# A change to a kernel

A Trainium2 kernel in raw Bass. Each change is traced through the code before it is run; then its result is given, and at the end why.

## The inputs

From the reference program:

~~~python
D_MODEL = 1024
BATCH = 1
SEQ = 512
DEPTH = 1
DEC_BATCH = 8
DEC_SEQ = 4
PAST_LEN = 4096
PAGE_SIZE = 128
W_MIX = 512
N_BRANCH = 4
RG_BLOCKS = 8
RG_BLOCK = W_MIX // RG_BLOCKS
RG_CONV = 4
RG_C = 8.0
CONF_CONV = 31
POOL_WINDOWS = (2, 4, 8, 16)
POOL_GROUPS = len(POOL_WINDOWS)
POOL_GW = W_MIX // POOL_GROUPS
POOL_BUF = max(POOL_WINDOWS) - 1
SC_CONV = 3
D_FF = -(-8 * D_MODEL // (3 * 256)) * 256
IN_COLS = 8 * W_MIX + N_BRANCH * D_MODEL
ALPHA = (2 * DEPTH) ** 0.25
BETA = (8 * DEPTH) ** -0.25
LN_EPS = 1e-5
kernel_name = "hybrid_rglru_conformer_pool_shortconv_decode_step"
~~~

The reference program's inputs, by name, type and shape:

~~~text
x_prompt: float32 [1, 512, 1024]
x_sample: float32 [8, 4, 1024]
state_rglru_h: float32 [1, 8, 512]
state_rglru_conv: float32 [1, 8, 3, 512]
state_conformer_conv: float32 [1, 8, 30, 512]
state_pool: float32 [1, 8, 15, 512]
state_shortconv: float32 [1, 8, 2, 512]
w_in: float32 [1, 1024, 8192]
rg_conv_w: float32 [1, 4, 512]
rg_conv_b: float32 [1, 512]
rg_w_a: float32 [1, 8, 64, 64]
rg_b_a: float32 [1, 512]
rg_w_x: float32 [1, 8, 64, 64]
rg_b_x: float32 [1, 512]
rg_lambda: float32 [1, 512]
cf_conv_w: float32 [1, 31, 512]
cf_conv_b: float32 [1, 512]
cf_ln_g: float32 [1, 512]
cf_ln_b: float32 [1, 512]
pool_w: float32 [1, 4, 128, 128]
pool_scale: float32 [1, 512]
sc_conv_w: float32 [1, 3, 512]
w_branch: float32 [1, 4, 512, 1024]
w_out: float32 [1, 1024, 1024]
ln1_g: float32 [1, 1024]
ln1_b: float32 [1, 1024]
w_ff_gate: float32 [1, 1024, 2816]
w_ff_up: float32 [1, 1024, 2816]
w_ff_down: float32 [1, 2816, 1024]
ln2_g: float32 [1, 1024]
ln2_b: float32 [1, 1024]
~~~

## The kernel

This version passes the check below. Parts that the changes do not touch are left out, as marked.

~~~python
from contextlib import ExitStack
import concourse.bass as bass
from concourse import mybir
F32 = mybir.dt.float32
F32R = mybir.dt.float32r
ALU = mybir.AluOpType
ACT = mybir.ActivationFunctionType
ds = bass.ds
P = 128
D = 1024
W = 512
SEQ = 512
B, T = 8, 4
NT = SEQ + B * T
HALF = NT // 2
FF = 2816
KD, KW, KF = D // P, W // P, FF // P
RING = 4
# ... lines 19 to 23 left out
GATE_COL = 8 * W
BRANCH_ORDER = (3, 2, 0, 1)
U_MIX = KW * 8
U_OUT = U_MIX + 4 * 2 * KD
# ... lines 28 to 30 left out
U_QUAD = U_MIX + 32
# ... lines 32 to 46 left out
class Chain:
# ... lines 48 to 50 left out
    def link(self, ins):
        ins.then_inc(self.sem, 1)
# ... lines 53 to 56 left out
    def enter(self, i, per):
        self.start += self.local if isinstance(self.base, int) else 0
# ... lines 59 to 66 left out
def build(nc, i_, o_):
    with ExitStack() as ctx:
        def sem(name):
            return ctx.enter_context(nc.semaphore(name))
        CH = NT * 4
# ... lines 72 to 90 left out
        raw = [new(f"raw{s}", [P, 8, P], F32) for s in range(RING)]
        w_hi = [new(f"w_hi{s}", [P, 8, P], F32R) for s in range(RING)]
        w_lo = [new(f"w_lo{s}", [P, 8, P], F32R) for s in range(RING)]
        at_f = take(KD * CH)
        at_s = take(4 * CH)
        ident = new("ident", [P, P], F32)
# ... lines 97 to 105 left out
        bn_mv = new("bn_mv", [P, SEQ // P + 1, 2], F32)
        bn_rs = new("bn_rs", [P, SEQ // P + 1, 2], F32)
# ... lines 108 to 110 left out
        S = [at(f"scr{j}", [P, NT], F32, at_s + j * CH) for j in range(4)]
# ... lines 112 to 128 left out
        b_std = at("b_std", [P, NT], F32, at_v)
        b_mean = at("b_mean", [P, NT], F32, at_u + 4 * CH)
        b_tmp = at("b_tmp", [P, NT], F32, at_s + 2 * CH)
# ... lines 132 to 160 left out
        h_rows = at("h_rows", [1 + B, W], F32, at_u + 4 * CH)
# ... lines 162 to 200 left out
        def nth(q, d, per=1):
            return q * per + d if isinstance(q, int) else q[0] * (2 * per) + (q[1] * per + d)
        def has(q, back):
            return not isinstance(q, int) or q >= back
        def landed(q):
            half = q // 2 if isinstance(q, int) else q[0] + q[1] // 2
            return half * 16 + 16 * (LANDED_Q + 1)
        def hidden(q):
            return q + 2 if isinstance(q, int) else q[0] * 2 + (q[1] + 2)
# ... lines 210 to 212 left out
        misc_tok = at("misc_tok", [M_ROWS, W], F32, at_i + 4 * D)
        conf_tok = at("conf_tok", [120, 2, W], F32, at_i + 4 * D + 4 * W)
        pool_tok = at("pool_tok", [120, W], F32, at_i + 4 * D + 12 * W)
        ln_tok = at("ln_tok", [32, P], F32, at_i + 4 * D + 16 * W)
        sm_raw = at("sm_raw", [P, 12, P], F32, at_i + 4 * D + 16 * W + 4 * P)
        assert at_i + 4 * D + 16 * W + 4 * P + 48 * P <= at_y + 6 * KW * CH
# ... lines 219 to 237 left out
        aux = ctx.enter_context(nc.psum_tensor("aux", [P, 4, 512], F32))
# ... lines 239 to 275 left out
        w_hi_ready, w_lo_ready = sem("w_hi_ready"), sem("w_lo_ready")
        first_landed, first_hi_ready, first_lo_ready = map(
            sem, ("first_landed", "first_hi_ready", "first_lo_ready"))
        unit_done = sem("unit_done")
# ... lines 280 to 284 left out
        dve = sem("dve_steps")
# ... lines 286 to 294 left out
        bsq_ready, bvar_ready, bstd_ready, bnorm_ready, bsig_ready = map(
            sem, ("bsq_ready", "bvar_ready", "bstd_ready", "bnorm_ready", "bsig_ready"))
# ... lines 297 to 330 left out
        bn_var, bn_std, bn_scale = sem("bn_var"), sem("bn_std"), sem("bn_scale")
# ... lines 332 to 350 left out
        def _(sp):
            nc.disable_value_cache = True
            def unit(u, s, src):
                if not (isinstance(u, int) and u < RING):
                    sp.wait_ge(w_lo_ready, u - (RING - 1))
                sp.dma_start(raw[s][:, 0:src.shape[1], :], src).then_inc(raw_landed[s], 16)
            def in_col(idx, c):
                return w_in[:, :, ds(IN_ORDER[idx] * W + c * P, P)]
            sp.dma_start(xs_tok[:, :], x_s).then_inc(x_landed[4], 16)
            for j in range(SEQ // P):
                sp.dma_start(x_tok[:, j, :], x_p[:, j, :]).then_inc(x_landed[j], 16)
                if j < 2:
                    half = slice(j * (KD // 2), (j + 1) * (KD // 2))
                    sp.dma_start(raw[0][:, half, :], in_col(0, 0)[:, half, :])\
# ... lines 365 to 398 left out
            with sp.Fori(1, KW - 1 + 1) as c_1:
# ... lines 400 to 414 left out
            def bring_back(j, part):
                if part == 0:
                    sp.wait_ge(unit_done, U_MIX + 16)
# ... lines 418 to 426 left out
            for k in range(32):
                q, i, mm = k // 16, k % 16 // 4, k % 4 // 2
                cols = (gate_cols, branch_cols)[k % 2](BRANCH_ORDER[q], i, mm)
                unit(U_MIX + k, k % RING, cols)
# ... lines 431 to 447 left out
            for g in range(GATE_QUADS):
                q, i, u = 2 + g // 4, g % 4, U_QUAD + 4 * g
# ... lines 450 to 462 left out
            with sp.Fori(1, KD // RING + 1) as i_1:
# ... lines 464 to 469 left out
            for q in range(2):
                sp.wait_ge(w_lo_ready, U_FF + 2 * q + 2)
                for j, w in enumerate((w_g, w_u)):
                    sp.dma_start(raw[2 * q + j][:, :, :], w[:, :, (q + 2) * P:(q + 3) * P])\
                      .then_inc(raw_landed[2 * q + j], 16)
            with sp.Fori(1, QUADS // 2) as i:
                for p in range(2):
                    sp.wait_ge(right_lo_ready, i * 2 + (p - 1))
                    for j, w in enumerate((w_g, w_u)):
                        sp.dma_start(raw[2 * p + j][:, :, :], w[:, :, ds(i * (2 * P) + (p + 2) * P, P)])\
# ... lines 480 to 506 left out
        def _(pool):
            pool.memset(ident[:, :], 0.0).then_inc(consts, 1)
            pool.wait_ge(consts, 1)
            pool.affine_select(out=ident[:, :], in_=ident[:, :], compare_op=ALU.not_equal, fill=1.0,
# ... lines 511 to 518 left out
            pool.memset(bn_mv[:, :, :], 1.0).then_inc(bn_zero, 1)
# ... lines 520 to 524 left out
            def lo(u, s, n):
                pool.wait_ge(w_hi_ready, u + 1)
                pool.tensor_tensor(w_lo[s][:, 0:n, :], raw[s][:, 0:n, :], w_hi[s][:, 0:n, :].bitcast(F32),
                                   ALU.subtract).then_inc(w_lo_ready, 1)
            first = slice(0, KD // 2)
            pool.wait_ge(first_hi_ready, 1)
            pool.tensor_tensor(w_lo[0][:, first, :], raw[0][:, first, :], w_hi[0][:, first, :].bitcast(F32),
                               ALU.subtract).then_inc(first_lo_ready, 1)
            rest = slice(KD // 2, KD)
            pool.wait_ge(w_hi_ready, 1)
            pool.tensor_tensor(w_lo[0][:, rest, :], raw[0][:, rest, :], w_hi[0][:, rest, :].bitcast(F32),
                               ALU.subtract).then_inc(w_lo_ready, 1)
            pool.wait_ge(w_lo_ready, 2)
            for u in range(2, RING):
                lo(u, u, 8)
# ... lines 540 to 565 left out
                pool.tensor_tensor(steps(m[:, SEQ:NT]), steps(m[:, SEQ:NT]), sa(cin_pad, PAD_C, PAD_C),
                                   ALU.subtract).then_inc(cin_used, 1)
                pool.wait_ge(cin_used, c + 2)
                after(link(pool.tensor_copy(Y_C[:, c, :], m[:, 0:NT])))
                pool.tensor_tensor(Y_C[:, c + KW, :], m[:, 0:NT], Y_C[:, c, :].bitcast(F32), ALU.subtract)\
                    .then_inc(yc_made, 1)
                pool.wait_ge(yc_made, c + 1)
            for c in range(KW):
                for j in range(8):
                    u = RING + 8 * c + j
                    lo(u, u % RING, 8 if u < U_MIX else (8, KW)[u % 2])
                    if c == 0 and j == 2:
                        pool.wait_ge(sm_hi_ready, 1)
                        pool.tensor_tensor(sm_lo[:, :, :], sm_raw[:, :, :], sm_hi[:, :, :].bitcast(F32),
                                           ALU.subtract).then_inc(sm_lo_ready, 1)
                    if j == 5:
                        window_step(c, 0)
                        if c >= 1:
                            window_step(c, 1)
                    if j == 6:
                        for step in range(2, c + 1):
                            window_step(c, step)
                    if j == 7:
                        window_mean(c)
            for u in range(RING):
                lo(U_MIX + RING + u, u, (8, KW)[u % 2])
            pool.wait_ge(bsq_ready, 1)
            after(link(pool.tensor_tensor(bsq[:, 0, :], bsq[:, 0, :], bsq[:, 1, :], ALU.add)))
            link(pool.tensor_tensor(bsq[:, 0, :], bsq[:, 0, :], bsq[:, 2, :], ALU.add))
            after(link(pool.tensor_tensor(bsq[:, 1, :], bconv[:, 0, :], bconv[:, 1, :], ALU.add)))
# ... lines 596 to 605 stand in the diff
                pool.tensor_tensor(dst[:, :, :], raw[s][:, :, :], src_hi[:, :, :].bitcast(F32),
                                   ALU.subtract).then_inc(w_lo_ready, 1)
            def x1_lo(h, k):
                cols = slice(h * HALF, (h + 1) * HALF)
                pool.wait_ge(x1_hi_ready, h * KD + k + 1)
                pool.tensor_tensor(x_lo[:, k, cols], merged[:, k, cols], x_hi[:, k, cols].bitcast(F32),
                                   ALU.subtract).then_inc(x1_lo_ready, 1)
            for u in range(RING):
                lo(U_OUT + u, u, 8)
            for m in range(RING):
                lo_to(U_OUT + RING + m, wx_lo[m], wx_hi[m], m)
            lo(U_FF, 0, 8)
            lo(U_FF + 1, 1, 8)
            for k in range(KD):
                x1_lo(0, k)
                if k % 4 == 3:
                    lo(U_FF + 2 + k // 4, 2 + k // 4, 8)
            for k in range(KD // 2):
                x1_lo(1, k)
            with pool.Fori(0, KD // 4) as i:
                for j in range(12):
                    lo(i * 12 + (U_DOWN + j), j % RING, DOWN_SPLIT[j % 3])
            pool.wait_ge(row_vecs, 32)
            for n, (j, cols) in enumerate(((3, slice(0, D)), (2, slice(D // 2, D)), (1, slice(D // 2, D)))):
                t = r_tok[:, j, cols]
                pool.wait_ge(row_normed, n + 1)
                pool.tensor_tensor(t, t, g_row[:, cols], ALU.mult).then_inc(pool_rows, 1)
                pool.wait_ge(pool_rows, 2 * n + 1)
                pool.tensor_tensor(t, t, b_row[:, cols], ALU.add).then_inc(pool_rows, 1)
        @block.scalar
        def _(act):
            def hi(u, s):
                count = (u // RING) * 16 + 16 if isinstance(u, int) else u_quot(u, s)
                if isinstance(u, int) and u >= U_DOWN:
                    count += QUADS // 2 * 16
                act.wait_ge(raw_landed[s], count)
                act.activation(w_hi[s][:, :, :], raw[s][:, :, :], ACT.Copy).then_inc(w_hi_ready, 1)
# ... lines 643 to 683 left out
            act.activation(w_hi[0][:, 0:KD // 2, :], raw[0][:, 0:KD // 2, :], ACT.Copy).then_inc(first_hi_ready, 1)
# ... lines 685 to 689 left out
            act.wait_ge(w_hi_ready, 1)
# ... lines 691 to 705 left out
            act.activation(bn_rs[:, 0:1, 0:1], ones[:, 0:1], ACT.Copy).then_inc(tails_taken, 1)
# ... lines 707 to 710 left out
            def pack_tails(c):
                act.wait_ge(cin_used, c + 2)
                act.wait_ge(ax_used, c + 2)
                for (buf, w, n0, n1) in ((glu_pad, PAD_B, 0, 240), (cin_pad, PAD_C, 240, 360),
                                         (ax_pad, PAD_A, 360, 384), (dch_pad, PAD_D, 384, 400)):
                    ins = act.activation(steps(packed[:, n0:n1]), sa(buf, w, T, w), ACT.Copy)
                ins.then_inc(rows_packed, 1)
# ... lines 718 to 733 left out
            with act.Fori(0, KW - 1) as c:
# ... lines 735 to 766 left out
            def g_high(j):
                act.wait_ge(g_made_ready, j + 1)
                act.activation(g_made_hi[j][:, :, :], g_made[j][:, :, :], ACT.Copy).then_inc(g_hi_ready, 1)
            def gt_high(g, j):
                act.wait_ge((gt1_ready, gt2_ready, gt4_ready)[j], g + 1)
                if not (isinstance(g, int) and g == 0):
# ... lines 773 to 782 left out
            def gate_quad(q, i, last=False):
                u, g = i * 4 + (U_MIX + 16 * q), quad_of(q, i)
                first = isinstance(g, int) and g == 0
# ... lines 786 to 822 left out
            def pairs(q, i, tails=False, jobs=False, to_quads=False):
                u = i * 4 + (U_MIX + 16 * q)
# ... lines 825 to 827 left out
                    act.wait_ge(unit_done, u + 3)
                    act.activation(halves(sig[1][:, :]), slot(0), ACT.Sigmoid).then_inc(tile_out[0], 1)
                    for j in range(2):
                        gt_high(0, j)
                    act.wait_ge(gt3_ready, 1)
                    used(u + 1, 1)
                    hi(u + 2 + RING, 2)
                    used(u + 3, 3)
                    return
                if tails:
                    pack_tails(KW - 1)
                gate(u, 0, 0)
                if jobs:
                    side(4 * (i - 1))
                if q == 0 and i == 3:
                    g_high(3)
                used(u + 1, 1)
                if jobs:
                    side(4 * (i - 1) + 1)
                if tails:
                    store_tails(KW - 1)
                if q == 0 and i == 2:
                    act.wait_ge(bvar_ready, 1)
                    act.activation(b_std[:, :], b_std[:, :], ACT.Sqrt).then_inc(bstd_ready, 1)
                if q == 1 and isinstance(i, int):
                    for c in range(KW):
                        branch_gate(c)
                gate(u + 2, 2, 1)
                if q == 1 and isinstance(i, int):
                    act.wait_ge(sqrt_ready, 2)
# ... lines 858 to 870 stand in the diff
            pairs(0, 0, tails=True)
            act.wait_ge(tile_out[1], U_MIX // 2 + 2)
            act.activation(bsq[:, :, :], bconv[:, :, :], ACT.Square).then_inc(bsq_ready, 1)
            act.wait_ge(tails_stored, 1 + 9 * 16 * KW)
            act.activation(agate[:, :, :], agate[:, :, :], ACT.Gelu_apprx_tanh).then_inc(gelu_ready, 1)
            for i in range(1, KD // 2):
                pairs(0, i, jobs=True)
            act.wait_ge(th_ready, KW)
            for j in (2, 3):
                act.wait_ge(spilled[j], 2 * 16)
            for c0, c1 in ((0, 1), (1, KW)):
                act.activation(sq_th[:, c0:c1, :], th[:, c0:c1, :], ACT.Sqrt, bias=1e-30).then_inc(sqrt_ready, 1)
            pairs(1, 0)
            with act.Fori(1, KD // 2 - 1) as i:
                pairs(1, i)
            pairs(1, KD // 2 - 1, to_quads=True)
            for i in range(KD // 2):
                gate_quad(2, i)
            act.wait_ge(h_turned, 1)
            act.activation(h_rows[:, :], aux[0:1 + B, 0, :], ACT.Copy).then_inc(h_copied, 1)
            with act.Fori(0, 3) as i:
                gate_quad(3, i)
            gate_quad(3, 3, last=True)
            def square(h, m):
                act.wait_ge(r_ready, h * KD + m + 1)
                part = merged[:, m, h * HALF:(h + 1) * HALF]
                if m == 0:
                    if h == 1:
                        act.wait_ge(acc_ready, 1)
                        act.wait_ge(sq_summed, KD - 2)
# ... lines 901 to 924 left out
            for m in range(KD):
                if m < RING:
                    act.wait_ge(raw_landed[m], ((U_OUT + RING) // RING) * 16 + 16)
                    act.wait_ge(unit_done, U_OUT)
                    act.activation(wx_hi[m][:, :, :], raw[m][:, :, :], ACT.Copy).then_inc(w_hi_ready, 1)
# ... lines 930 to 949 left out
            def left_high(q, p):
# ... lines 951 to 955 left out
                act.activation(w_hi[2 * p][:, :, :], raw[2 * p][:, :, :], ACT.Copy).then_inc(left_hi_ready, 1)
            def right_high(q, p):
# ... lines 958 to 962 left out
                act.activation(w_hi[2 * p + 1][:, :, :], raw[2 * p + 1][:, :, :], ACT.Copy)\
# ... lines 964 to 1021 left out
            with act.Fori(1, QUADS // 2 - 1) as i:
# ... lines 1023 to 1065 left out
            act.activation(bn_rs[:, 0:1, 0:1], bn_mv[:, 0:1, 1:2], ACT.Sqrt, bias=EPS)
# ... lines 1067 to 1071 left out
            for n, (j0, j1, c0, c1) in enumerate(LAST):
                act.wait_ge(rows_turned, KD + n)
                ins = act.activation(r_tok[:, j0:j0 + 2, D - P:D],
                                     aux[:, 1 - n, 0:2 * P].rearrange("p (j n) -> p j n", j=2), ACT.Copy)
                if n == 0:
                    ins = act.activation(rs_tok[:, D - P:D], aux[0:B * T, 1, 2 * P:3 * P], ACT.Copy)
                ins.then_inc(rows_out, 1)
                act.wait_ge(bn_var, n + 1)
                act.activation(bn_rs[:, j0:j1, 0:1], bn_mv[:, j0:j1, 1:2], ACT.Sqrt, bias=EPS).then_inc(bn_std, 1)
                act.wait_ge(bn_scale, n + 1)
                for j, c in (((3, 0), (2, D // 2)), ((1, D // 2),))[n]:
                    t = r_tok[:, j, c:D]
                    act.activation(t, t, ACT.Identity, scale=bn_rs[:, j, 0:1], bias=bn_rs[:, j, 1:2])\
                       .then_inc(row_normed, 1)
        @block.tensor
        def _(pe):
# ... lines 1088 to 1095 left out
            def unit(u, s, xs, ps_slot, first=True, last=True, n0=0, ready=None):
                pe.wait_ge(w_lo_ready, u + 1)
                n = len(xs)
                for k, (xh, xl) in enumerate(xs):
                    if ready:
                        pe.wait_ge(ready, n0 + k + 1)
                    for j, (w, x) in enumerate(((w_lo, xh), (w_hi, xl), (w_hi, xh))):
                        for h in range(2):
                            ps = slot(ps_slot) if isinstance(ps_slot, int) else ps_slot
# ... lines 1105 to 1110 left out
            for _ in range(8):
                pe.transpose(aux[:, 1, 0:P], ident[:, :], ident[:, :])
            pe.wait_ge(x_landed[4], 16)
            for k in range(KD):
                mm = pe.transpose(aux[:, 3, k * 32:k * 32 + 32], xs_tok[:, k * P:k * P + P],
                                  ident[0:32, 0:32])
            mm.then_inc(turned, 1)
            for _ in range(6):
                pe.transpose(aux[:, 1, 0:P], ident[:, :], ident[:, :])
            def turn_x(j):
                pe.wait_ge(x_landed[j], 16)
                h, n = j // 2, j % 2 * P
                for k in range(KD):
                    if j == 2 and k == KD - 2:
                        pe.wait_ge(x_lo_ready, 1)
                    mm = pe.transpose(turned_rows(h, k // 2)[:, k % 2, n:n + P], x_tok[:, j, k * P:k * P + P],
                                      ident[:, :])
                    if n and k % 2:
                        mm.then_inc(turned, 1)
            def first_unit(h, chunks):
                bank, cols = ((main[:, 0, 0:SPLIT], slice(0, SPLIT)),
                              (main[:, 1, 0:NT - SPLIT], slice(SPLIT, NT)))[h]
                for k in chunks:
                    pe.wait_ge(x_lo_ready, 4 * h + k // 2 + 2)
                    pe.wait_ge(*((first_lo_ready, 1) if k < KD // 2 else (w_lo_ready, 1)))
                    for t, (w, x) in enumerate(((w_lo, x_hi), (w_hi, x_lo), (w_hi, x_hi))):
                        mm = pe.matmul(bank, w[0][:, k, :], x[:, k, cols], start=(k == 0 and t == 0),
                                       stop=(k == KD - 1 and t == 2))
                return mm
            x_in = [(x_hi[:, k, :], x_lo[:, k, :]) for k in range(KD)]
# ... lines 1141 to 1148 stand in the diff
            first_unit(0, range(KD // 2, KD))
            first_unit(1, range(KD)).then_inc(unit_done, 1)
            unit(1, 1, x_in, 1)
            pe.wait_ge(small_landed, 16 * N_SMALL)
            for c in range(KW):
                pe.transpose(aux[:, 0, c * M_ROWS:(c + 1) * M_ROWS], misc_tok[:, c * P:c * P + P],
                             ident[0:M_ROWS, 0:M_ROWS])
            pe.transpose(aux[:, 0, KW * M_ROWS:KW * M_ROWS + 32], ln_tok[:, :], ident[0:32, 0:32])\
              .then_inc(turned, 1)
            for g in range(2):
                for c in range(2):
                    for half in range(2):
                        mm = pe.transpose(aux[:, 1 + g, c * 240 + half * 120:c * 240 + half * 120 + 120],
                                          conf_tok[:, half, (2 * g + c) * P:(2 * g + c + 1) * P],
                                          ident[0:120, 0:120])
                mm.then_inc(turned, 1)
            for c in range(KW):
                mm = pe.transpose(aux[:, 3, c * 120:c * 120 + 120], pool_tok[:, c * P:c * P + P],
                                  ident[0:120, 0:120])
            mm.then_inc(turned, 1)
            def turn_tails(c):
                pe.wait_ge(ax_used, c + 2)
                pe.wait_ge(tails_out, c + 1)
                for j, (buf, w) in enumerate(((ax_pad, PAD_A), (glu_pad, PAD_B), (cin_pad, PAD_C),
                                              (dch_pad, PAD_D))):
                    pe.transpose(aux[0:30, 1, j * P:j * P + P], buf[:, w + SEQ - 30:w + SEQ], ident[:, :])
                pe.wait_ge(rows_packed, c + 1)
                for j in range(3):
                    pe.transpose(aux[0:120, 0, j * P:j * P + P], packed[:, 120 * j:120 * j + 120], ident[:, :])
                pe.transpose(aux[0:40, 0, 3 * P:4 * P], packed[:, 360:400], ident[:, :])\
                  .then_inc(tails_taken, 1)
            with pe.Fori(0, KW - 1) as c:
# ... lines 1181 to 1212 left out
            def pairs(q, i, xs, branch_ready, tails=False, jobs=False):
                for mm_ in range(2):
                    u = i * 4 + (U_MIX + 16 * q + 2 * mm_)
                    t2_ = i * 2 + ((U_MIX + 16 * q) // 2 + mm_ + 1)
# ... lines 1217 to 1241 left out
            def gate_quad(q, i, xs, branch_ready):
                u, g = i * 4 + (U_MIX + 16 * q), quad_of(q, i)
                t2_ = i * 2 + ((U_MIX + 16 * q) // 2 + 1)
                first = isinstance(g, int) and g == 0
                bank_a, bank_b, bank_c = main[:, 0, 0:HALF], aux[:, 1, 0:HALF], main[:, 1, 0:HALF]
                left, right = (w_hi[0], w_lo[0]), (w_hi[1], w_lo[1])
# ... lines 1248 to 1252 left out
                pe.wait_ge(w_lo_ready, u + 1)
# ... lines 1254 to 1261 left out
                pe.wait_ge(w_lo_ready, u + 2)
# ... lines 1263 to 1273 left out
            for q in range(4):
                yq = (Y_D, Y_C, Y_A, Y_C)[q]
                xs = [(yq[:, k, :], yq[:, KW + k, :]) for k in range(KW)]
                if q == 3:
                    pe.wait_ge(h_kept, KW)
                    for c in range(KW):
                        mm = pe.transpose(aux[0:1 + B, 0, c * P:c * P + P], h_last[:, c, :], ident[:, :])
# ... lines 1281 to 1286 left out
                if q == 1:
                    with pe.Fori(0, KD // 2) as i:
                        pairs(q, i, xs, branch_ready)
                if q == 2:
                    gate_quad(q, 0, xs, branch_ready)
                    with pe.Fori(1, KD // 2) as i:
                        gate_quad(q, i, xs, branch_ready)
                if q == 3:
                    with pe.Fori(0, 4) as i:
# ... lines 1296 to 1319 left out
            for h in range(2):
                for m in range(KD):
# ... lines 1322 to 1324 left out
                    if h == 0:
                        pe.wait_ge(w_lo_ready, U_OUT + m + 1)
                    w = (w_hi[m], w_lo[m]) if m < RING else (wx_hi[m - RING], wx_lo[m - RING])
                    if step < RING:
# ... lines 1329 to 1332 left out
                        if step == RING - 1:
                            pe.wait_ge(merged_ready, KD)
                            for j in range(RING):
                                half_unit(w_hi[j], w_lo[j], xs[KD - 2:], main[:, j, 0:HALF], 0,
# ... lines 1337 to 1344 left out
            for j in range(4):
                pe.wait_ge(w_lo_ready, U_FF + j + 1)
# ... lines 1347 to 1350 left out
                if j == 0:
                    half_unit(w_hi[j], w_lo[j], x_in[:KH], ff_bank(j, 0), 0, ready=x1_lo_ready, last=False)
                    sums(1)
                    half_unit(w_hi[j], w_lo[j], x_in[KH:], ff_bank(j, 0), 0, ready=x1_lo_ready,
                              first=False, k0=KH)
                else:
                    half_unit(w_hi[j], w_lo[j], x_in, ff_bank(j, 0), 0)
            pe.wait_ge(r_ready, 2 * KD)
            for k in range(KD):
                pe.wait_ge(x1_lo_ready, KD + k + 1)
                for j in range(2):
                    mm = half_unit(w_hi[j], w_lo[j], x_in[k:k + 1], ff_bank(j, 1), 1, first=(k == 0),
# ... lines 1363 to 1366 left out
            for j in range(2, 4):
                half_unit(w_hi[j], w_lo[j], x_in, ff_bank(j, 1), 1).then_inc(unit_done, 1)
# ... lines 1369 to 1374 left out
            def quad(q, p, before):
                bank_a, bank_b, bank_c = main[:, p, 0:HALF], aux[:, p, 0:HALF], main[:, 2 + p, 0:HALF]
                left, right = (w_hi[2 * p], w_lo[2 * p]), (w_hi[2 * p + 1], w_lo[2 * p + 1])
# ... lines 1378 to 1412 left out
            with pe.Fori(1, QUADS // 2 - 1) as i:
# ... lines 1414 to 1416 left out
            def turn_rows(m):
# ... lines 1418 to 1421 left out
                for j in range(NTILE):
                    pe.transpose(aux[:, m % 2, j * P:j * P + P], r[:, j * P:j * P + P], ident[:, :])
                pe.transpose(aux[0:B * T, 2 + m % 2, 0:P], r[:, SEQ:NT], ident[:, :]).then_inc(rows_turned, 1)
# ... lines 1425 to 1443 left out
            def turn_last(n):
# ... lines 1445 to 1447 left out
                for j in range(2):
                    mm = pe.transpose(aux[:, 1 - n, j * P:j * P + P], S[1][:, c0 + j * P:c0 + j * P + P], ident[:, :])
                if n == 0:
                    mm = pe.transpose(aux[0:B * T, 1, 2 * P:3 * P], S[1][:, SEQ:NT], ident[:, :])
                mm.then_inc(rows_turned, 1)
            pe.wait_ge(tile_out[1], T_DOWN + (KD - 1) // 2 + 1)
            for n, (j0, j1, c0, c1) in enumerate(LAST):
                k = 0
                for part, parts_ in enumerate(DOWN_SPLIT):
                    u = U_END - 3 + part
                    if n == 0:
                        pe.wait_ge(w_lo_ready, u + 1)
                    w_h, w_l = w_hi[u % RING], w_lo[u % RING]
# ... lines 1461 to 1473 left out
        def _(ve):
# ... lines 1475 to 1482 left out
            ve.tensor_copy(w_hi[0][:, KD // 2:KD, :], raw[0][:, KD // 2:KD, :]).then_inc(w_hi_ready, 1)
# ... lines 1484 to 1489 left out
            ve.wait_ge(w_hi_ready, 2)
            ve.wait_ge(w_lo_ready, 1)
            ve.tensor_tensor(w_lo[1][:, :, :], raw[1][:, :, :], w_hi[1][:, :, :].bitcast(F32), ALU.subtract)\
              .then_inc(w_lo_ready, 1)
# ... lines 1494 to 1622 left out
            def product(q, i, mm, quad=False):
                u = i * 4 + (U_MIX + 16 * q)
                ve.wait_ge(tile_out[0], i * 2 + ((U_MIX + 16 * q) // 2 + (1 - mm if quad else mm) + 2))
# ... lines 1626 to 1634 left out
                ve.wait_ge(tile_out[1], i * 2 + ((U_MIX + 16 * q) // 2 + (1 - mm if quad else mm) + 2))
# ... lines 1636 to 1639 left out
            def decay_start(c):
                s_d = S[0]
                if isinstance(c, int):
# ... lines 1643 to 1672 left out
            def statistics(n, mean, var, prod2, sem_out):
                ve.wait_ge(b_summed, 1)
                link(ve.tensor_scalar(halves(mean[:, :]), aslot(0), 1.0 / n, None, ALU.mult))
                after(ch.base + ch.local)
                ve.tensor_scalar(halves(var[:, :]), aslot(1), 1.0 / n, None, ALU.mult).then_inc(b_read, 1)
                after(link(ve.tensor_tensor(prod2[:, :], mean[:, :], mean[:, :], ALU.mult)))
                ve.wait_ge(b_read, 1)
                after(link(ve.tensor_tensor(var[:, :], var[:, :], prod2[:, :], ALU.subtract)))
                ve.tensor_scalar(var[:, :], var[:, :], 0.0, EPS, ALU.max, ALU.add).then_inc(sem_out, 1)
# ... lines 1682 to 1687 left out
            def g_sum(j, n0=0, n1=3):
                if j and n0 == 0:
                    ve.wait_ge(spilled[(0, 0, 0, 2)[j]], 2 * 16)
                t = g_made[j][:, :, :]
                kh, kl = (b[max(j - 1, 0)][:, :, :].bitcast(F32) for b in (g_made_hi, g_made_lo))
                (a11h, a11l), (a12h, a12l) = x_part(0, 0), x_part(KH_, 0)
                (a21h, a21l), (a22h, a22l) = x_part(0, 1), x_part(KH_, 1)
                steps_ = (((a21h, a22h, ALU.add), (t, a21l, ALU.add), (t, a22l, ALU.add)),
                          ((kl, kh, ALU.add), (t, a11h, ALU.subtract), (t, a11l, ALU.subtract)),
                          ((kl, kh, ALU.add), (a12h, t, ALU.subtract), (t, a12l, ALU.add)),
                          ((a11h, a21h, ALU.subtract), (t, a11l, ALU.add), (t, a21l, ALU.subtract)))[j]
                for n in range(n0, n1):
                    x, y_, op = steps_[n]
                    ins = ve.tensor_tensor(t, x, y_, op)
                    if n < 2:
                        after(link(ins))
                    else:
                        ins.then_inc(g_made_ready, 1)
            def g_low(j):
                ve.wait_ge(g_hi_ready, j + 1)
                ve.tensor_tensor(g_made_lo[j][:, :, :], g_made[j][:, :, :], g_made_hi[j][:, :, :].bitcast(F32),
                                 ALU.subtract).then_inc(g_lo_ready, 1)
                ve.wait_ge(g_lo_ready, j + 1)
            def branch_norm(i):
                t = bconv[:, i, :]
                after(link(ve.tensor_tensor(t, t, b_mean[:, :], ALU.subtract)))
                ve.tensor_tensor(t, t, b_std[:, :], ALU.mult).then_inc(bnorm_ready, 1)
            product(0, 0, 0)
            g_sum(0)
            product(0, 0, 1)
            softplus()
            g_low(0)
            product(0, 1, 0)
            g_sum(1)
            product(0, 1, 1)
            g_low(1)
            for c in range(KW):
                ve.wait_ge(yc_ready, c + 1)
# ... lines 1726 to 1736 stand in the diff
            product(0, 2, 1)
            branch_norm(0)
            branch_norm(1)
            g_sum(3)
            product(0, 3, 0)
            g_low(3)
            branch_norm(2)
            branch_norm(3)
            product(0, 3, 1)
            decay_start(0)
            gb11, gb21 = raw[0][:, 0:KH_, :], raw[0][:, KH_:KD, :]
            gb12, gb22 = raw[1][:, 0:KH_, :], raw[1][:, KH_:KD, :]
            def gt_two(g, u):
                for s_ in range(2):
                    ve.wait_ge(raw_landed[s_], u * 4 + 16)
                if not (isinstance(g, int) and g == 0):
                    ve.wait_ge(gp5_done, g)
                ve.tensor_tensor(gt[0][:, :, :], gb12, gb11, ALU.subtract).then_inc(gt1_ready, 1)
                ve.tensor_tensor(gb12, gb22, gb12, ALU.subtract).then_inc(gt3_ready, 1)
            def gt_third(g):
                ve.wait_ge(gt1_ready, g + 1)
                if not (isinstance(g, int) and g == 0):
                    ve.wait_ge(gp6_done, g)
                ve.tensor_tensor(gt[1][:, :, :], gb22, gt[0][:, :, :], ALU.subtract).then_inc(gt2_ready, 1)
            def gt_fourth(g):
                ve.wait_ge(gt2_ready, g + 1)
                if not (isinstance(g, int) and g == 0):
                    ve.wait_ge(gt_lo_ready, g * 3)
                ve.tensor_tensor(gt[2][:, :, :], gb21, gt[1][:, :, :], ALU.subtract).then_inc(gt4_ready, 1)
            def gt_low(g, j):
                ve.wait_ge(gt_hi_ready, g * 3 + (j + 1))
                ve.tensor_tensor(gt_lo[j][:, :, :], gt[j][:, :, :], gt_hi[j][:, :, :].bitcast(F32),
                                 ALU.subtract).then_inc(gt_lo_ready, 1)
            def branch_out(i):
                ve.wait_ge(byhi_ready, i + 1)
                ve.tensor_tensor(Y_C[:, i + KW, :], bconv[:, i, :], Y_C[:, i, :].bitcast(F32), ALU.subtract)\
                  .then_inc(yb_ready, 1)
            def w_low(u, s, n):
                ve.wait_ge(w_hi_ready, u + 1)
                ve.tensor_tensor(w_lo[s][:, 0:n, :], raw[s][:, 0:n, :], w_hi[s][:, 0:n, :].bitcast(F32),
                                 ALU.subtract).then_inc(w_lo_ready, 1)
            def gate_quad(q, i, last=False):
                u, g = i * 4 + (U_MIX + 16 * q), quad_of(q, i)
                w_low(u + 3, 3, KW)
# ... lines 1781 to 1786 stand in the diff
                ve.wait_ge(g_kept_1_ready, g + 1)
                ve.wait_ge(tile_out[1], i * 2 + ((U_MIX + 16 * q) // 2 + 1))
                ve.tensor_tensor(sig[0][:, 0:HALF], aux[:, 1, 0:HALF], g_kept_1[:, :], ALU.add)\
                  .then_inc(gc11_ready, 1)
                if not last:
                    gt_low(g + 1, 1)
                ve.wait_ge(gp3_done, g + 1)
                ve.wait_ge(g_kept_2_ready, g + 1)
                ve.tensor_tensor(sig[1][:, 0:HALF], main[:, 1, 0:HALF], g_kept_2[:, :], ALU.add)\
                  .then_inc(gc12_ready, 1)
                if not last:
                    w_low(u + 4, 0, 8)
                ve.wait_ge(unit_done, u + 2)
                ve.wait_ge(g_kept_5_ready, g + 1)
                ve.tensor_tensor(sig[1][:, HALF:NT], main[:, 0, 0:HALF], g_kept_5[:, :], ALU.add)\
                  .then_inc(gc22_ready, 1)
                if not last:
                    w_low(u + 5, 1, 8)
                if q == 2:
                    branch_out(i)
                if not last:
                    w_low(u + 6, 2, KW)
                product(q, i, 1, quad=True)
# ... lines 1810 to 1824 stand in the diff
            with ve.Fori(1, KD // 2 - 1) as i:
                ch.enter(i - 1, 2 + PER_REC)
                second_quarter(i)
            ch.leave(KD // 2 - 2)
            last_i = KD // 2 - 1
# ... lines 1830 to 1846 stand in the diff
            with ve.Fori(0, 3) as i:
                ch.enter(i, 4)
                gate_quad(3, i)
            ch.leave(3)
            gate_quad(3, 3, last=True)
            ch.flush()
            def residual(m, u_done, t_val, n0, out):
                ve.wait_ge(unit_done, u_done)
                ve.scalar_tensor_tensor(halves(S[2][:, :]), halves(x_lo[:, m, :].bitcast(F32)), ALPHA,
                                        down_slot(m), ALU.mult, ALU.add).then_inc(tile_out[m % 2], 1)
                ve.wait_ge(tile_out[m % 2], t_val)
                ve.scalar_tensor_tensor(out, x_hi[:, m, :].bitcast(F32), ALPHA, S[2][:, :],
                                        ALU.mult, ALU.add).then_inc(r_ready, 1)
                ve.wait_ge(r_ready, n0 + m + 1)
            def residual_half(h, m):
                step, cols = h * KD + m, slice(h * HALF, (h + 1) * HALF)
                bank = main[:, step % 4, 0:HALF]
                ve.wait_ge((half_done, unit_done)[h], (0, U_OUT)[h] + m + 1)
                ve.scalar_tensor_tensor(bank, x_lo[:, m, cols].bitcast(F32), ALPHA, bank,
                                        ALU.mult, ALU.add).then_inc(half_out, 1)
                ve.wait_ge(half_out, step + 1)
                ve.scalar_tensor_tensor(merged[:, m, cols], x_hi[:, m, cols].bitcast(F32), ALPHA, bank,
                                        ALU.mult, ALU.add).then_inc(r_ready, 1)
                ve.wait_ge(r_ready, step + 1)
                if 1 <= m < KD - 1:
                    if m == 1:
                        ve.wait_ge(rsq_ready, h * KD + 1)
                    if m == KD - 2:
                        if h == 1:
                            ve.wait_ge(stat_done, 1)
# ... lines 1877 to 1905 left out
            def halves_of(p):
                return (raw[2 * p][:, 0:KH, :], raw[2 * p + 1][:, 0:KH, :],
                        raw[2 * p][:, KH:KD, :], raw[2 * p + 1][:, KH:KD, :])
# ... lines 1909 to 1965 left out
            def left_low(q, p):
                ve.wait_ge(left_hi_ready, nth(q, 1))
                ve.tensor_tensor(w_lo[2 * p][:, :, :], raw[2 * p][:, :, :], w_hi[2 * p][:, :, :].bitcast(F32),
                                 ALU.subtract).then_inc(left_lo_ready, 1)
            def right_low(q, p):
                s_ = 2 * p + 1
                ve.wait_ge(right_hi_ready, nth(q, 1))
                ve.tensor_tensor(w_lo[s_][:, :, :], raw[s_][:, :, :], w_hi[s_][:, :, :].bitcast(F32),
# ... lines 1974 to 2045 left out
            with ve.Fori(1, QUADS // 2 - 1) as i:
# ... lines 2047 to 2075 left out
                    link(ve.bn_stats(bn[:, j, m, :], r_tok[:, j, m * P:m * P + P]))
                link(ve.bn_stats(bn[0:B * T, NTILE, m, :], rs_tok[:, m * P:m * P + P]))
            for m in range(KD - 1):
                if m >= 2:
                    ve.wait_ge(rows_turned, m - 1)
                residual(m, U_DOWN + 3 * m + 3, T_DOWN + m // 2 + 2, 2 * KD, S[m % 2][:, :])
                if m >= 1:
                    row_statistics(m - 1)
            def residual_last(n):
                c0, c1 = LAST[n][2:]
                bank = main[:, 2 + n, 0:c1 - c0]
                ve.wait_ge(last_done, n + 1)
                ve.scalar_tensor_tensor(bank, x_lo[:, KD - 1, c0:c1].bitcast(F32), ALPHA, bank,
                                        ALU.mult, ALU.add).then_inc(last_out, 1)
                ve.wait_ge(last_out, n + 1)
                ve.scalar_tensor_tensor(S[1][:, c0:c1], x_hi[:, KD - 1, c0:c1].bitcast(F32), ALPHA, bank,
                                        ALU.mult, ALU.add).then_inc(r_ready, 1)
            def last_statistics(h, j0, j1):
                ve.wait_ge(rows_out, KD + h)
                for j in range(j0, j1):
                    q = P if j < NTILE else B * T
                    t = r_tok[:, j, D - P:D] if j < NTILE else rs_tok[:, D - P:D]
                    link(ve.bn_stats(bn[0:q, j, KD - 1, :], t))
                after(ch.base + ch.local)
                for j in range(j0, j1):
                    q = P if j < NTILE else B * T
                    ins = ve.bn_aggr(bn_mv[0:q, j, :], bn[0:q, j, :, :].rearrange("p k s -> p (k s)"))
                    if j < j1 - 1:
                        link(ins)
                ins.then_inc(bn_var, 1)
# ... lines 2106 to 2113 stand in the diff
                                                   ALU.subtract, ALU.mult)))
            def finish(t, q, j, cols):
                ve.scalar_tensor_tensor(t, t, bn_rs[0:q, j, 0:1], b_ps[0:q, cols], ALU.mult, ALU.add)\
                  .then_inc(rows_ready, 1)
            left = slice(0, D // 2)
            ve.wait_ge(rows_turned, KD - 2)
            row_statistics(KD - 2)
            residual_last(0)
            ve.wait_ge(bn_zero, 1)
            last_statistics(0, 2, NTILE + 1)
            last_scale(0, 2, NTILE + 1)
            ve.wait_ge(vecs_copied, 2)
            weigh(rs_tok[:, :], B * T, NTILE, slice(0, D))
            finish(rs_tok[:, :], B * T, NTILE, slice(0, D))
            weigh(r_tok[:, 2, left], P, 2, left)
            residual_last(1)
            finish(r_tok[:, 2, left], P, 2, left)
            last_statistics(1, 0, 2)
            ve.wait_ge(bn_var, 2)
            weigh(r_tok[:, 0, left], P, 0, left)
            last_scale(1, 0, 2)
            right = slice(D // 2, D)
            weigh(r_tok[:, 0, right], P, 0, right)
            finish(r_tok[:, 0, :], P, 0, slice(0, D))
            weigh(r_tok[:, 1, left], P, 1, left)
            finish(r_tok[:, 1, left], P, 1, left)
N_SMALL = 21
PER_REC = 8
PER_B = 4
_INS = ["x_prompt", "x_sample", "state_rglru_h", "state_rglru_conv", "state_conformer_conv", "state_pool",
# ... lines 2144 to 2146 left out
_OUTS = [("y_prompt", (1, SEQ, D)), ("y_sample", (B, T, D)),
         ("prompt_h", (1, 1, W)), ("prompt_rgc", (1, 1, 3, W)), ("prompt_cf", (1, 1, 30, W)),
         ("prompt_pool", (1, 1, 15, W)), ("prompt_sc", (1, 1, 2, W)),
         ("sample_h", (1, B, W)), ("sample_rgc", (1, B, 3, W)), ("sample_cf", (1, B, 30, W)),
         ("sample_pool", (1, B, 15, W)), ("sample_sc", (1, B, 2, W))]
def kernel(**inputs):
# ... lines 2153 to 2156 left out
    arrays, ins, outs = {}, {}, {}
    for name in _INS:
        a = _np.ascontiguousarray(inputs[name])
        arrays[f"in_{name}"] = a
        ins[name] = nc.dram_tensor(f"in_{name}", a.shape, mybir.dt.from_np(a.dtype), kind="ExternalInput").ap()
    for name, shape in _OUTS:
        outs[name] = nc.dram_tensor(f"out_{name}", shape, F32, kind="ExternalOutput").ap()
    build(nc, ins, outs)
    r = _run(nc, [arrays], core_ids=[0])
    return tuple(r.results[0][f"out_{name}"] for name, _ in _OUTS)
~~~

## The check

Each version is built for the chip and then run in the instruction-level simulator with its race detector on. The run must end, and the outputs must be finite and agree with the reference within bounds. A version can fail by a data race, a semaphore race, a deadlock, NaN or inf, wrong values, a read of memory that it has not written, or a refusal by the build. The simulator fills memory that was never written with NaN and refuses most reads of bytes that still belong to an earlier tile.

## Change 1, to the kernel above

~~~diff
--- before.py
+++ after.py
@@ -596,10 +596,9 @@
             link(pool.tensor_tensor(bsq[:, 0, :], bsq[:, 0, :], bsq[:, 3, :], ALU.add))
             after(link(pool.tensor_tensor(bsq[:, 1, :], bsq[:, 1, :], bconv[:, 2, :], ALU.add)))
             pool.tensor_tensor(bsq[:, 1, :], bsq[:, 1, :], bconv[:, 3, :], ALU.add).then_inc(bsq_summed, 1)
-            with pool.Fori(2, (U_QUAD - U_MIX) // RING) as i:
+            with pool.Fori(2, 16 // RING + 1) as i:
                 for u in range(RING):
                     lo(i * RING + (U_MIX + u), u, (8, KW)[u % 2])
-            lo(U_QUAD, 0, 8)
             pool.wait_ge(w_lo_ready, U_OUT)
             def lo_to(u, dst, src_hi, s):
                 pool.wait_ge(w_hi_ready, u + 1)
@@ -858,13 +857,15 @@
                     act.activation(th[:, 2:KW, :], th[:, 2:KW, :], ACT.Identity, bias=1.0).then_inc(one_th_ready, 1)
                 if q == 1:
                     keep_states(i)
-                if q == 0 and i < 3:
+                if q == 0 and i == 0:
                     g_high(i)
                 if jobs:
                     side(4 * (i - 1) + 2)
                 used(u + 3, 3)
                 if jobs:
                     side(4 * (i - 1) + 3)
+                if q == 0 and 0 < i < 3:
+                    g_high(i)
             act.wait_ge(lam_ready, 1)
             act.activation(spv[:, 1, :], spv[:, 0, :], ACT.Exp).then_inc(z_ready, 1)
             act.activation(bn_rs[:, 1:2, 0:1], ones[:, 0:1], ACT.Sigmoid)
@@ -1141,8 +1142,13 @@
             def in_tile(idx, c):
                 pe.wait_ge(tile_out[idx % 2], c * 4 + (idx // 2 + 1))
                 unit(c * 8 + idx, idx % RING, x_in, idx % 2)
+            def warm(n):
+                for _ in range(n):
+                    pe.transpose(aux[:, 1, 0:P], ident[:, :], ident[:, :])
             turn_x(0)
+            warm(3)
             turn_x(1)
+            warm(5)
             first_unit(0, range(0, KD // 2))
             turn_x(2)
             turn_x(3)
@@ -1726,11 +1732,10 @@
                 ve.tensor_tensor(Y_C[:, c + KW, :], pool_t[:, c, :], Y_C[:, c, :].bitcast(F32),
                                  ALU.subtract).then_inc(yc_split, 1)
             ve.wait_ge(yc_split, KW)
-            g_sum(2, 0, 1)
             statistics(W, b_mean, b_std, b_tmp, bvar_ready)
             ve.wait_ge(spilled[1], 2 * 16)
             product(0, 2, 0)
-            g_sum(2, 1, 3)
+            g_sum(2)
             ve.wait_ge(bstd_ready, 1)
             after(link(ve.reciprocal(b_std[:, :], b_std[:, :])))
             g_low(2)
@@ -1781,6 +1786,8 @@
                 if not last:
                     gt_two(g + 1, u + 4)
                     gt_third(g + 1)
+                    if isinstance(g, int) and g == 0:
+                        gt_low(0, 2)
                     gt_fourth(g + 1)
                     gt_low(g + 1, 0)
                 ve.wait_ge(unit_done, u + 1)
@@ -1810,15 +1817,25 @@
                 if not last:
                     gt_low(g + 1, 2)
                 product(q, i, 0, quad=True)
+            def low(u, s, n):
+                ve.wait_ge(w_hi_ready, u + 1)
+                ve.tensor_tensor(w_lo[s][:, 0:n, :], raw[s][:, 0:n, :], w_hi[s][:, 0:n, :].bitcast(F32),
+                                 ALU.subtract).then_inc(w_lo_ready, 1)
             def second_quarter(i):
+                u = i * 4 + (U_MIX + 16)
                 decay_and_input(i)
                 product(1, i, 0)
                 recurrence(i)
+                low(u + 4, 0, 8)
+                low(u + 5, 1, KW)
                 decay_start(i + 1)
                 branch_low(i)
                 product(1, i, 1)
+                low(u + 6, 2, 8)
+                low(u + 7, 3, KW)
             ve.wait_ge(gelu_ready, 1)
             ve.wait_ge(sqrt_ready, 1)
+            ve.wait_ge(w_lo_ready, U_MIX + 20)
             second_quarter(0)
             ch.flush()
             ve.wait_ge(sqrt_ready, 2)
@@ -1830,17 +1847,16 @@
             decay_and_input(last_i)
             recurrence(last_i)
             gt_two(0, U_QUAD)
+            w_low(U_QUAD, 0, 8)
             branch_low(last_i)
             product(1, last_i, 0)
             gt_third(0)
             gt_fourth(0)
             gt_low(0, 0)
             gt_low(0, 1)
-            ve.wait_ge(w_lo_ready, U_QUAD + 1)
             w_low(U_QUAD + 1, 1, 8)
             product(1, last_i, 1)
             w_low(U_QUAD + 2, 2, KW)
-            gt_low(0, 2)
             for i in range(KD // 2):
                 gate_quad(2, i)
             ch.flush()
@@ -2106,8 +2122,10 @@
             def last_scale(h, j0, j1):
                 ve.wait_ge(bn_std, h + 1)
                 after(link(ve.reciprocal(bn_rs[:, j0:j1, 0:1], bn_rs[:, j0:j1, 0:1])))
-                ve.scalar_tensor_tensor(bn_rs[:, j0:j1, 1:2], bn_mv[:, j0:j1, 0:1], -1.0,
-                                        bn_rs[:, j0:j1, 0:1], ALU.mult, ALU.mult).then_inc(bn_scale, 1)
+                for j in ((2, 3), (1,))[h]:
+                    ins = ve.tensor_scalar(bn_rs[:, j, 1:2], bn_mv[:, j, 0:1], bn_rs[:, j, 0:1], -1.0,
+                                           ALU.mult, ALU.mult)
+                ins.then_inc(bn_scale, 1)
                 ve.wait_ge(bn_scale, h + 1)
             def weigh(t, q, j, cols):
                 after(link(ve.scalar_tensor_tensor(t, t, bn_mv[0:q, j, 0:1], g_ps[0:q, cols],
~~~

### Trace

1. Hunks in order.
   - Pool: `Fori(2, 8)` becomes `Fori(2, 5)`, and `lo(U_QUAD, 0, 8)` goes (w_lo, raw, w_lo_ready).
   - ACT `pairs`: `g_high(1)` and `g_high(2)` move behind `used(u + 3, 3)` and the last side job (g_made_hi, g_hi_ready).
   - PE: `warm(3)` and `warm(5)` write `aux[:, 1, 0:P]`.
   - DVE: `g_sum(2)` is no longer split around `statistics` (g_made[2]).
   - DVE `gate_quad`: `gt_low(0, 2)` sits inside the first quad.
   - DVE: `low` is added, with four calls in `second_quarter`, and a wait on w_lo_ready for U_MIX+20.
   - DVE tail: `w_low(U_QUAD, 0, 8)` is added, a wait is removed, `gt_low(0, 2)` is removed.
   - DVE `last_scale`: one op over j0:j1 becomes per-row `tensor_scalar` ops.

2. Are all units split exactly once? U_MIX = 32, U_OUT = 96, U_QUAD = 64. Pool trips i=2, 3, 4 make units 40-43, 44-47, 48-51. In DVE `second_quarter(i)`, u = 48+4i. i=0 gives 52-55, i=1 gives 56-59, and i=2 (last trip of `Fori(1, 3)`) gives 60-63. `w_low` then takes 64, 65, 66, and `gate_quad` takes 67. No gap and no duplicate. Slots are 0,1,2,3 and widths 8, KW, 8, KW, equal to the former `(8, KW)[u % 2]`.

3. Can w_lo_ready be met by mixed increments? Pool ends its run at 52 and then sits at `pool.wait_ge(w_lo_ready, U_OUT)`. DVE starts only after `ve.wait_ge(w_lo_ready, U_MIX + 20)` = 52. DVE raises 53 to 96 and only then does Pool resume. The two writers are separated by these two lines.

4. Buffer reuse for unit 52: DVE overwrites w_lo[0], which held unit 48. `low` waits for w_hi_ready 53. The former Pool `lo` relied on that same wait. The body of `gate` is left out, but PE has to have released w_hi[0] from unit 48 before ACT can write it. Pool's write of w_lo[0] for 48 is covered by the wait for 52. SP reloads raw[0] for unit 56 after w_lo_ready 53, that is, after DVE's read finished. Middle trip i=1: unit 56 waits w_hi_ready 57 and unit 60's load waits 57. Last trip: unit 63 waits w_hi_ready 64.

5. Can DVE now block itself in `second_quarter`? `low(52)` needs ACT's high part of slot 0, which follows `gate(u, 0, 0)`. `low(53)` needs `used(49, 1)`. Both need units 48 and 49 done, and `product(1, i, 0)` needs those already. `low(54)` follows `gate(u + 2, 2, 1)`, whose sigmoid `product(1, i, 1)` consumes. `low(55)` needs `keep_states(i)` and `used(51, 3)`. `recurrence(i)` and `decay_start(i + 1)` come before it on DVE. Unit 51 needs w_lo 52 and the PSUM slot that `product(1, i, 0)` released. SP's load of 55 needs w_lo_ready 52. The printed lines close no cycle; the body of `keep_states` is left out.

6. Does Pool reach 52 without DVE's later code? Unit 51's high part comes from `used(47, 3)` in pairs(0, 3). DVE has passed `product(0, 3, 1)` before it waits. The products of the first quarter are issued ahead of that wait, so it is reachable.

7. Tail: `gt_two(0, U_QUAD)` waits raw_landed 64*4+16 = 272 = 17*16 on slots 0 and 1. It overwrites gb12, which is raw[1]; raw[0] stays intact, so `w_low(64)` subtracts unchanged data. `w_low(64)` waits w_hi_ready 65. That high part needs unit 60 done, and its w_lo was made in trip i=2. gt3_ready, which ACT awaits before unit 65, is raised earlier in `gt_two`. The exact place of `hi(64)` lies in lines 825-827, left out. The removed wait for U_QUAD+1 covered Pool's increment; DVE now makes that increment itself before `w_low(65)`.

8. Is `gt_low(0, 2)` too late or out of order? Quad 0 on DVE now runs w_low(67), gt_two(1), gt_third(1), gt_low(0,2), gt_fourth(1), gt_low(1,0). The gt_lo_ready counts are 1 and 2 from the tail, then 3. `gt_fourth(1)` waits gt_lo_ready 3, met by the preceding instruction. That wait also keeps gt[2] unchanged until its low part is read. gt_two and gt_third write gt[0] and gt[1], which `gt_low(0,2)` does not read. `gt_low(0, 2)` now stands behind DVE's waits for gp5_done and gp6_done at 1. If PE used gt_lo[2] before those two products, this would be a cycle. PE's order is in left-out lines. One printed sign: for g+1, `gt_low(g + 1, 2)` overwrites gt_lo[2] only after unit_done u+2, whereas gt_lo[0] and gt_lo[1] are overwritten behind gp5 and gp6. That fits the gt[2] product coming after both. ACT's third high part did not need DVE's quad code before, because DVE used to await it ahead of the quads.

9. `g_high` moves. i=1: DVE issues product(0,1,0) before `g_low(1)`, so unit 39 can finish and ACT reaches g_high(1). i=2: DVE waits in `g_low(2)` ahead of product(0,2,1). ACT must first pass `used(43, 3)`. Unit 43 writes the branch slot, released by product(0,2,0), which is issued earlier. `gate(42)` waits for PE. bstd_ready comes from ACT at an earlier line. Side jobs 2, 3, 6 and 7 are left out; nothing printed makes them wait on later DVE steps.

10. `g_sum(2)` whole: the three steps run with the same links, and the spilled[0] wait is kept through `n0 == 0`. Its inputs g_made_hi[1] and g_made_lo[1] are next overwritten in no printed line before it. The number of links stays the same, and `statistics` uses the running count.

11. Does `warm` destroy turned data in aux bank 1? turn_x(0) and turn_x(1) use `turned_rows(0, ...)`, turn_x(2) and turn_x(3) use `turned_rows(1, ...)`. Only for j == 2, k == 6 is there a wait on x_lo_ready 1, guarding aux bank 3 where the sample rows were turned. So half 1 uses aux, and half 0 does not use bank 3. `first_unit` waits x_lo_ready 2 before writing main bank 0, which fits half 0 lying in main. Both warm calls precede turn_x(2), so bank 1 then holds nothing needed; the Trainium skill's PSUM page has PE writes landing in issue order. The definition of `turned_rows` is left out.

12. `last_scale`: h=0 writes rows 2 and 3, h=1 writes row 1. Readers of column 1 are ACT's `(3, 0), (2, D // 2)` and then `(1, D // 2)`, exactly those. `finish` for rows 4 and 0 reads column 0 only, and `weigh` reads bn_mv. The operands are [P,1] tensor, [P,1] fp32 pointer and immediate: legal on DVE, since the Trainium skill on VectorE admits [P,1] scalars. The value mean*rstd*(-1) is the same. The reciprocal is awaited through `after(link(...))`. Only row 3 increments for h=0; row 2 was issued earlier on DVE, a strict FIFO queue, as `pack_tails` does on ACT.

13. Weighing: no certain fault appears. The riskiest new access is DVE's writing of w_lo for units 52-63 beside Pool, closed by `ve.wait_ge(w_lo_ready, U_MIX + 20)` and Pool's wait for U_OUT. The remaining doubt is a deadlock through side jobs or the order of PE's products in left-out lines. The forecast is a pass.

Verdict before the run: it passes the check (chance of passing: 83 in 100).

### Result

The version failed with a data race.

~~~text
RaceCondition: Single-core race (core 0)
READ(g_made_lo1_119) without proper synchronization with prior op WRITE(merged_75) which is DVE instruction #301, but this READ is only synchronized with DVE instructions through #299.
Prior Instruction I-7798 : DVE TensorTensor wait:S[unit_done]>=42 out=[dt.float32@merged_75_set+2176:[[4352, 128], [1, 544]]] in=[dt.float32@main_set+1024:[[2048, 128], [512, 2], [1, 272]], dt.float32@sig0_91_set:[[544, 128], [1, 544]]] op=AluOpType.mult  update:S[tile_out1]++1
Current Instruction I-7800 : DVE TensorTensor wait:S[spilled0]>=32 out=[dt.float32@g_made2_116_set:[[1088, 128], [1, 1088]]] in=[dt.float32@g_made_lo1_119_set:[[1088, 128], [1, 1088]], dt.float32@g_made_hi1_123_set:[[1088, 128], [1, 1088]]] op=AluOpType.add  update:S[dve_steps]++1
~~~

## Trying a fix

The message names two DVE instructions. The prior one waits for unit_done 42 and writes at merged offset 2176 = 4 * 544, row 4: `product(0, 2, 0)`. The current one reads `g_made_lo[1]` and `g_made_hi[1]`: the first step of `g_sum(2)`. So `g_made_lo[1]` shares bytes with merged row 4, against step 10. The split read it in `g_sum(2, 0, 1)`, before the product reused those bytes; joining the pieces as `g_sum(2)` behind the product reads them afterwards. A semaphore wait there would only order a read of destroyed data. The first step must precede the product. It also belongs before `statistics`, whose buffers likely overlie other bytes of that pair. All of `g_sum(2)` can go there: its later steps read only x parts and `g_made[2]`. `g_sum(3)` uses neither kl nor kh.

~~~diff
--- before.py
+++ after.py
@@ -1733,8 +1733,8 @@
                                  ALU.subtract).then_inc(yc_split, 1)
             ve.wait_ge(yc_split, KW)
+            g_sum(2)
             statistics(W, b_mean, b_std, b_tmp, bvar_ready)
             ve.wait_ge(spilled[1], 2 * 16)
             product(0, 2, 0)
-            g_sum(2)
             ve.wait_ge(bstd_ready, 1)
             after(link(ve.reciprocal(b_std[:, :], b_std[:, :])))
~~~

The read of `g_made_lo[1]` returns to its former place, and `after(link(ins))` waits for it before the product. `g_sum(2)` stays whole, its links keep their number, and the spilled[0] wait stood there before. `g_made[2]` was already live across `statistics` and the product, so finishing it earlier overwrites nothing new. The remaining risk is a second fault hidden so far, in the moved `g_high` calls, the DVE splits or the first quad. A pass is likelier than not. Chance of passing: 77 in 100.

The patched version passed the check.

The run confirms that the early read of `g_made_lo[1]` and the change's other hunks together pass the check; the patched version was not run on a chip. The patch cures the fault and keeps `g_sum(2)` whole, but gives up `statistics` running ahead of it. "It also belongs before `statistics`" guesses at left-out allocations: the read has to precede the product, and nothing printed requires the earlier place.

## Why change 1 failed

The rule is that an operand has to be read before its bytes are reused. The overlap comes from the message, the order from the code. Before the change, `g_sum(2, 0, 1)` ahead of the product protected the read, with `after(link(ins))` awaiting it. A chip would be harmed: a landed write leaves the wrong operand, and the Trainium skill's VectorE page says the DRAIN does not make a same-engine read after write safe.

The trace in hindsight. Step 10 went wrong. It said of `g_made_hi[1]` and `g_made_lo[1]` that they "are next overwritten in no printed line before it". It checked links and the `spilled[0]` wait, but not what `product(0, 2, 0)` writes, and took different names to mean different bytes.

The printed code gave two signs. `ve.wait_ge(spilled[1], 2 * 16)` stands directly before that product, as a guard likely needed if the product overwrites something of index 1 that was being stored away. And `kl, kh` for j=2 come from `max(j - 1, 0)` = 1, with the old split placing exactly that one read ahead of the guard and the other two steps behind the product. The overlap itself is in an allocation that is not printed, and the line of `product` that writes merged row 4 is left out as well.

Step 13 repeated the omission by ranking the w_lo handover as the riskiest access. The unit counts of step 2, the 52 and 96 handover of step 3 and the per-row `last_scale` of step 12 recount correctly, and the patched version passed with those hunks in place.

To carry over. When an instruction is moved across another in a kernel that places buffers by address, list the bytes that each of them reads and writes, and ask whether either writes bytes that the other touches under another name. A wait on a spill semaphore in front of the crossed instruction is a sign that it may.
